# Batched 64×64 matmul restructured: block-diagonal B tiles, new A, B and output layouts, load prefetch, and accumulation in 32-row column groups

A Trainium2 kernel in Tile, reviewed for correctness before it was run.

## The reference

~~~python
import numpy as np
def setup_inputs():
    return {
        "a": np.random.randn(1024, 64, 64).astype(np.float32),
        "b": np.random.randn(1024, 64, 64).astype(np.float32),
    }
def reference(a: np.ndarray, b: np.ndarray) -> np.ndarray:
    return np.matmul(a, b).astype(np.float32)
import numpy as _np_drawn
_drawn = setup_inputs
def setup_inputs():
    _np_drawn.random.seed(54678304)
    return _drawn()
~~~

## The kernel before

This version passed the check below.

~~~python
from contextlib import ExitStack
import concourse.bass as bass
import concourse.tile as tile
from concourse import bass_utils, mybir
from concourse.masks import make_identity
from concourse._compat import with_exitstack
fp32 = mybir.dt.float32
bf16 = mybir.dt.bfloat16
@with_exitstack
def kernel_body(
    ctx: ExitStack,
    tc: tile.TileContext,
    a: bass.AP,
    b: bass.AP,
    out: bass.AP,
):
    nc = tc.nc
    B, M, K = a.shape
    _, _, N = b.shape
    assert (M, K, N) == (64, 64, 64)
    LG = 64 if B % 64 == 0 else B
    CG = 16
    STORE_BF16 = False
    A_BUFS = 3
    SBUF_BUFS = 3
    PSUM_BUFS = 3
    assert B % LG == 0 and LG % CG == 0
    n_lg = B // LG
    n_cg = LG // CG
    P2_LG = LG // 2
    P2_CG = CG // 2
    S4_CG = CG // 4
    a_v = a.rearrange("(g p h) r n -> g h r p n", p=P2_LG, h=2)
    b_v = b.rearrange("(g s h) r n -> g h r s n", s=P2_LG, h=2)
    consts = ctx.enter_context(tc.tile_pool(name="consts", bufs=1))
    a_pool = ctx.enter_context(tc.tile_pool(name="a_pool", bufs=1))
    lg_pool = ctx.enter_context(tc.tile_pool(name="lg", bufs=SBUF_BUFS))
    cg_pool = ctx.enter_context(tc.tile_pool(name="cg", bufs=2 * PSUM_BUFS))
    ps_pool = ctx.enter_context(
        tc.tile_pool(name="ps", bufs=PSUM_BUFS, space=bass.MemoryType.PSUM)
    )
    identity = consts.tile([128, 128], bf16)
    make_identity(nc, identity)
    a_tiles = []
    for ai in range(A_BUFS):
        a_diag = a_pool.tile([128, P2_LG, 128], bf16, name=f"a_diag_{ai}")
        nc.vector.memset(a_diag, 0.0)
        a_tiles.append(a_diag)
    out_dt = bf16 if STORE_BF16 else fp32
    for lg in range(n_lg):
        i0 = lg * LG
        a_sb = a_tiles[lg % A_BUFS]
        for h in range(2):
            nc.gpsimd.dma_start(
                out=a_sb[64 * h : 64 * h + 64, :, 64 * h : 64 * h + 64],
                in_=a_v[lg, h],
            )
        b_sb = lg_pool.tile([128, P2_LG, 64], bf16, name="b_sb")
        for s0 in range(0, P2_LG, P2_LG // 2):
            nc.gpsimd.dma_start(
                out=b_sb[:, s0 : s0 + P2_LG // 2, :],
                in_=b_v[lg, :, :, s0 : s0 + P2_LG // 2, :],
            )
        o_sb = lg_pool.tile([128, LG // 4, 128], out_dt, name="o_sb")
        for cg in range(n_cg):
            p0 = cg * P2_CG
            t_ps = ps_pool.tile([128, P2_CG, 128], bf16, name="t_ps")
            for pp in range(P2_CG):
                nc.tensor.transpose(
                    t_ps[:, pp, :], a_sb[:, p0 + pp, :], identity
                )
            t_sb = cg_pool.tile([128, P2_CG, 128], bf16, name="t_sb")
            nc.vector.tensor_copy(t_sb[:], t_ps[:])
            o_ps = ps_pool.tile([128, S4_CG, 128], fp32, name="o_ps")
            for pp in range(P2_CG):
                p = p0 + pp
                sigma, colp = pp // 2, pp % 2
                orows = slice(64 * colp, 64 * colp + 64)
                stat = t_sb[:, pp, :].rearrange("k (hh mm) -> k hh mm", hh=2)
                for j in range(2):
                    nc.tensor.matmul(
                        o_ps[orows, sigma, 64 * j : 64 * j + 64],
                        stat[:, :, j::2],
                        b_sb[:, p, :],
                        start=True,
                        stop=True,
                    )
            half = S4_CG // 2
            dst = o_sb[:, cg * S4_CG : (cg + 1) * S4_CG, :]
            nc.vector.tensor_copy(dst[:, :half, :], o_ps[:, :half, :])
            nc.scalar.copy(dst[:, half:, :], o_ps[:, half:, :])
        o_dst = out[i0 : i0 + LG].rearrange(
            "(q b4) (t u) c -> b4 t q u c", b4=4, u=2
        )
        if STORE_BF16:
            nc.gpsimd.dma_start(out=o_dst, in_=o_sb[:, :, :])
        else:
            nc.sync.dma_start(out=o_dst, in_=o_sb[:, :, :])
_INS = ['a', 'b']
_OUTS = [((1024, 64, 64), 'float32')]
def kernel(**inputs):
    import numpy as _np
    import concourse.bacc as _bacc
    import concourse.tile as _tile
    from concourse import mybir as _mybir
    from concourse.bass_utils import run_bass_kernel_spmd as _run
    nc = _bacc.Bacc("TRN2", target_bir_lowering=False, num_devices=1)
    arrays, args = {}, []
    for name in _INS:
        a = _np.ascontiguousarray(inputs[name])
        if a.dtype.kind in "iu":
            a = a.astype(_np.int64)
        arrays[f"in_{name}_dram"] = a
        args.append(nc.dram_tensor(f"in_{name}_dram", a.shape, _mybir.dt.from_np(a.dtype), kind="ExternalInput").ap())
    for i, (shape, dtype) in enumerate(_OUTS):
        dt = _mybir.dt.from_np(_np.dtype(dtype))
        args.append(nc.dram_tensor(f"out_{i}_dram", shape, dt, kind="ExternalOutput").ap())
    with _tile.TileContext(nc) as tc:
        kernel_body(tc, *args)
    r = _run(nc, [arrays], core_ids=[0])
    got = tuple(r.results[0][f"out_{i}_dram"] for i in range(len(_OUTS)))
    return got[0]
~~~

## The change

The kernel multiplies 1024 pairs of 64×64 matrices, 64 pairs per trip. Four batches share the 128 contraction rows: B sits block-diagonally in four persistent zeroed bf16 tiles, and A is loaded in long contiguous runs, cast to bf16 and transposed on the PE with even and odd k separated. Each matmul yields 32 output rows for four batches at once, and two matmuls (u = 0, 1) accumulate the full k range in PSUM. Loads run three trips ahead, and all DRAM views give runs of at least 512 bytes.

~~~diff
--- before.py
+++ after.py
@@ -16,87 +16,101 @@
 ):
     nc = tc.nc
     B, M, K = a.shape
     _, _, N = b.shape
-    assert (M, K, N) == (64, 64, 64)
-    LG = 64 if B % 64 == 0 else B
-    CG = 16
-    STORE_BF16 = False
-    A_BUFS = 3
-    SBUF_BUFS = 3
-    PSUM_BUFS = 3
-    assert B % LG == 0 and LG % CG == 0
-    n_lg = B // LG
-    n_cg = LG // CG
-    P2_LG = LG // 2
-    P2_CG = CG // 2
-    S4_CG = CG // 4
-    a_v = a.rearrange("(g p h) r n -> g h r p n", p=P2_LG, h=2)
-    b_v = b.rearrange("(g s h) r n -> g h r s n", s=P2_LG, h=2)
+    assert (M, K, N) == (64, 64, 64) and B % 64 == 0
+    T = 64
+    n_t = B // T
+    AHEAD = 3
+    NB = 4
+    a_v = a.rearrange("(t h g) (mp v) k -> t (g mp) h (v k)", h=4, g=16, v=8)
+    b_v = b.rearrange("(t h g) (kp u) n -> t h kp g (u n)", h=4, g=16, u=2)
+    o_v = out.rearrange("(t hq g4) (mo w) n -> t (g4 mo) hq (w n)", hq=16, g4=4, w=2)
     consts = ctx.enter_context(tc.tile_pool(name="consts", bufs=1))
-    a_pool = ctx.enter_context(tc.tile_pool(name="a_pool", bufs=1))
-    lg_pool = ctx.enter_context(tc.tile_pool(name="lg", bufs=SBUF_BUFS))
-    cg_pool = ctx.enter_context(tc.tile_pool(name="cg", bufs=2 * PSUM_BUFS))
-    ps_pool = ctx.enter_context(
-        tc.tile_pool(name="ps", bufs=PSUM_BUFS, space=bass.MemoryType.PSUM)
+    a_pool = ctx.enter_context(tc.tile_pool(name="a_pool", bufs=NB))
+    at_pool = ctx.enter_context(tc.tile_pool(name="at_pool", bufs=3))
+    o_pool = ctx.enter_context(tc.tile_pool(name="o_pool", bufs=3))
+    t_psum = ctx.enter_context(
+        tc.tile_pool(name="t_psum", bufs=4, space=bass.MemoryType.PSUM)
     )
+    o_psum = ctx.enter_context(
+        tc.tile_pool(name="o_psum", bufs=4, space=bass.MemoryType.PSUM)
+    )
+    b_tiles = []
+    for i in range(NB):
+        b_bd = consts.tile([128, 16, 4, 128], bf16, name=f"b_bd{i}")
+        b_tiles.append(b_bd)
+    a_tiles = {}
+    def load_a(t):
+        a_sb = a_pool.tile([128, 4, 8, 64], fp32, name="a_sb")
+        nc.sync.dma_start(
+            out=a_sb[:].rearrange("p h v k -> p h (v k)"), in_=a_v[t]
+        )
+        a_tiles[t] = a_sb
+    def load_b(t):
+        for h in range(4):
+            nc.gpsimd.dma_start(
+                out=b_tiles[t % NB][32 * h : 32 * h + 32, :, h, :], in_=b_v[t, h]
+            )
+    nc.vector.memset(b_tiles[0][:], 0.0)
+    load_a(0)
+    load_b(0)
     identity = consts.tile([128, 128], bf16)
     make_identity(nc, identity)
-    a_tiles = []
-    for ai in range(A_BUFS):
-        a_diag = a_pool.tile([128, P2_LG, 128], bf16, name=f"a_diag_{ai}")
-        nc.vector.memset(a_diag, 0.0)
-        a_tiles.append(a_diag)
-    out_dt = bf16 if STORE_BF16 else fp32
-    for lg in range(n_lg):
-        i0 = lg * LG
-        a_sb = a_tiles[lg % A_BUFS]
-        for h in range(2):
-            nc.gpsimd.dma_start(
-                out=a_sb[64 * h : 64 * h + 64, :, 64 * h : 64 * h + 64],
-                in_=a_v[lg, h],
-            )
-        b_sb = lg_pool.tile([128, P2_LG, 64], bf16, name="b_sb")
-        for s0 in range(0, P2_LG, P2_LG // 2):
-            nc.gpsimd.dma_start(
-                out=b_sb[:, s0 : s0 + P2_LG // 2, :],
-                in_=b_v[lg, :, :, s0 : s0 + P2_LG // 2, :],
-            )
-        o_sb = lg_pool.tile([128, LG // 4, 128], out_dt, name="o_sb")
-        for cg in range(n_cg):
-            p0 = cg * P2_CG
-            t_ps = ps_pool.tile([128, P2_CG, 128], bf16, name="t_ps")
-            for pp in range(P2_CG):
-                nc.tensor.transpose(
-                    t_ps[:, pp, :], a_sb[:, p0 + pp, :], identity
+    for i in range(1, NB):
+        nc.vector.memset(b_tiles[i][:], 0.0)
+    for t in range(1, AHEAD):
+        load_a(t)
+        load_b(t)
+    for t in range(n_t):
+        if t + AHEAD < n_t:
+            load_a(t + AHEAD)
+            load_b(t + AHEAD)
+        a_sb = a_tiles.pop(t)
+        b_bd = b_tiles[t % NB]
+        a_bf = at_pool.tile([128, 8, 4, 64], bf16, name="a_bf")
+        nc.vector.tensor_copy(
+            a_bf[:], a_sb[:].rearrange("p h v k -> p v h k")
+        )
+        a_cols = a_bf[:].rearrange("p v h k -> p v (h k)")
+        at_sb = at_pool.tile([128, 2, 2, 128, 4], bf16, name="at_sb")
+        for w in range(2):
+            at_ps = t_psum.tile([128, 4, 2, 128], bf16, name="at_ps")
+            for vo in range(4):
+                for u in range(2):
+                    nc.tensor.transpose(
+                        at_ps[:, vo, u, :], a_cols[:, 2 * vo + w, u::2], identity[:]
+                    )
+            for u in range(2):
+                nc.vector.tensor_copy(
+                    at_sb[:, w, u, :, :],
+                    at_ps[:, :, u, :].rearrange("p vo q -> p q vo"),
                 )
-            t_sb = cg_pool.tile([128, P2_CG, 128], bf16, name="t_sb")
-            nc.vector.tensor_copy(t_sb[:], t_ps[:])
-            o_ps = ps_pool.tile([128, S4_CG, 128], fp32, name="o_ps")
-            for pp in range(P2_CG):
-                p = p0 + pp
-                sigma, colp = pp // 2, pp % 2
-                orows = slice(64 * colp, 64 * colp + 64)
-                stat = t_sb[:, pp, :].rearrange("k (hh mm) -> k hh mm", hh=2)
-                for j in range(2):
-                    nc.tensor.matmul(
-                        o_ps[orows, sigma, 64 * j : 64 * j + 64],
-                        stat[:, :, j::2],
-                        b_sb[:, p, :],
-                        start=True,
-                        stop=True,
-                    )
-            half = S4_CG // 2
-            dst = o_sb[:, cg * S4_CG : (cg + 1) * S4_CG, :]
-            nc.vector.tensor_copy(dst[:, :half, :], o_ps[:, :half, :])
-            nc.scalar.copy(dst[:, half:, :], o_ps[:, half:, :])
-        o_dst = out[i0 : i0 + LG].rearrange(
-            "(q b4) (t u) c -> b4 t q u c", b4=4, u=2
+        o_sb = o_pool.tile([128, 4, 4, 2, 64], fp32, name="o_sb")
+        for gq in range(4):
+            o_ps = o_psum.tile([128, 2, 4, 64], fp32, name="o_ps")
+            for w in range(2):
+                for u in range(2):
+                    for g4 in range(4):
+                        g = 4 * gq + g4
+                        nc.tensor.matmul(
+                            o_ps[32 * g4 : 32 * g4 + 32, w, :, :],
+                            at_sb[:, w, u, 8 * g : 8 * g + 8, :].rearrange(
+                                "p mp vo -> p (mp vo)"
+                            ),
+                            b_bd[:, g, :, 64 * u : 64 * u + 64],
+                            start=(u == 0),
+                            stop=(u == 1),
+                        )
+            dst = o_sb[:, :, gq, :, :]
+            src = o_ps[:].rearrange("p w h n -> p h w n")
+            if gq % 2 == 0:
+                nc.scalar.copy(dst, src)
+            else:
+                nc.vector.tensor_copy(dst, src)
+        nc.sync.dma_start(
+            out=o_v[t], in_=o_sb[:].rearrange("p h q w n -> p (h q w n)")
         )
-        if STORE_BF16:
-            nc.gpsimd.dma_start(out=o_dst, in_=o_sb[:, :, :])
-        else:
-            nc.sync.dma_start(out=o_dst, in_=o_sb[:, :, :])
 _INS = ['a', 'b']
 _OUTS = [((1024, 64, 64), 'float32')]
 def kernel(**inputs):
     import numpy as _np
~~~

## The check

The check is the build for the chip, then a run in the instruction-level simulator with its race detector on. The run must end, and the outputs must be finite and agree with the reference within bounds. The ways it can end:

A. it passes
B. a data race: two accesses to the same memory (SBUF, PSUM or DRAM) that nothing orders, a PSUM bank conflict among them
C. a semaphore race: a wait that different increments can meet, or an increment or clear that is not ordered with a wait and can change what the wait sees
D. deadlock or hang: instructions wait on each other for ever, whether the build finds the cycle, the simulator stops, or the run times out
E. NaN or inf turns up in an output or on the way
F. wrong values: finite, but they differ from the reference by more than the check allows
G. a read of memory that was never written or still holds another tile's data, or an access out of bounds
H. the build refuses the kernel: no space, an operand or instruction that the hardware rules do not allow, or a check of the builder such as low-precision accumulation
I. the chip stops the program with an error

## The review, before the run

**Layout.** The input batch is t·64 + h·16 + g. With g = 4·gq + g4, the store view gives t·64 + hq·4 + g4 with hq = 4h + gq, which is the same batch. `o_sb` is ordered h, gq, w, n, so its flattened row matches `hq (w n)`.

For A, partition is 8g + mp and row m = 8mp + v. With v = 2vo + w this is m = 2(4mp + vo) + w, so mo = 4mp + vo. That matches the `(mp vo)` order of the stationary slice and the `(mo w)` split of the output.

The transpose input `a_cols[:, 2 * vo + w, u::2]` has columns h·64 + 2kp + u. The transposed partition is therefore 32h + kp, which is where `load_b` puts kp for block h. The two u terms cover all 64 values of k.

The merged DRAM groups are legal: 8·512 = 4096 for `(g mp)` and 32·128 = 4096 for `(g4 mo)`.

**Store shapes.** `o_v[t]` is [128, 16, 128] and the source is [128, 2048]. The counts are equal and the order is the same. The earlier store also paired unequal shapes, [4, 32, 16, 2, 64] with [128, 16, 128], and passed.

**B tiles.** `nc.vector.memset` covers all four tiles before their first load. Each DMA rewrites only `[32 * h : 32 * h + 32, :, h, :]`, so off-diagonal zeros persist across reuse. Trip t loads tile (t+3)%4, last read by the matmuls of trip t−1. Tile sees those reads on the same tile object and orders the write after them.

**A tiles.** Tiles t to t+3 are live with `bufs=NB` = 4. Tile t+3 takes the slot of t−1, whose only reader is the cast copy of trip t−1. In the code, the store of trip t follows the load for t+3 and precedes the load for t+4. It needs only loads up to t, so there is no cycle.

**Space.** SBUF per partition is B 4·16 KiB, A 4·8 KiB, `a_bf` and `at_sb` 3·(4+4) KiB, and output 3·8 KiB. That is 144 KiB plus the identity, below about 208 KiB. PSUM has `at_ps` at 4·2·128·2 = 2048 bytes and `o_ps` at 2·4·64·4 = 2048 bytes. Four buffers of each take exactly eight banks.

**PSUM accumulation.** Four groups are open together in one bank because the loop runs w, u, g4. Each is in its own quadrant through `o_ps[32 * g4 : 32 * g4 + 32, w, :, :]`. The Trainium skill's page "PSUM — Partial Sum Buffer" makes the clear per bank × quadrant, so a start at g4 = 1 leaves g4 = 0 alone.

Within one quadrant the order is w0u0, w0u1, w1u0, w1u1. The second start clears bits over finished w = 0 data and leaves the data itself. The earlier kernel already read such data safely. All 128 rows and 512 columns are written before evacuation.

**Transposes.** Output and input are both bf16, the output with 128-element contiguous aligned runs. Eight fill one bank and none accumulates. The two DVE copies read after them, and the next w uses another tile.

**Engine rules.** GpSimd issues the casting DMAs, and sync carries fp32 to fp32. GpSimd never touches PSUM. Every copy has at most three free dimensions. Each matmul has 256 output columns and matching (4, 64) shapes.

**Numerics.** Operands are bf16, accumulation is fp32 and k = 64, the same precision as before.

**Least trust.** The g4 = 3 output starts at partition 96 with no explicit tile position. The old kernel used only 0 and 64, so an assertion against 96 would be a build refusal. The skill's page "TensorE: Matmul & The Clock Gate" lists 0/32/64/96 as valid starts and takes the column tile from the output's start partition. M is exactly 32, so the output stays in its quadrant.

Chances: A 78%, B 3%, C 1%, D 2%, E 1%, F 4%, G 2%, H 8%, I 1%.

Forecast: A

## The result

The version passed the check. It also gave the right result on a Trainium2 chip.

## Why

**Result.** The check passed and the chip gave the right values. No variant with a part left out is shown, so each slip below is reasoned from the code and marked not run.

**Accumulation in shared banks.** This is the riskiest place. One `o_ps` tile is one 2 KiB bank (2·4·64·4 bytes) and receives 16 matmuls, eight of them with `start=(u == 0)`. By the Trainium skill's page "PSUM — Partial Sum Buffer", a start clears the written bits over the whole bank, but only in the 32-partition quadrants it writes.

The slice `o_ps[32 * g4 : 32 * g4 + 32, w, :, :]` gives each `g4` its own quadrant, so the four groups open at once do not clear each other. Within a quadrant the loops `for w`, `for u` finish w = 0 before the w = 1 start. That start clears the bits of finished columns and leaves their data in place.

Swapping the w and u loops would break this. The w = 1 start would come between w0u0 and w0u1, and on the chip w0u1 would then overwrite, losing the even-k half of every w = 0 row (not run).

**Index algebra.** Input batch 16h + 4·gq + g4 within a trip equals output batch 4·hq + g4 with hq = 4h + gq, the order of `o_sb`. Input row 8mp + 2vo + w equals 2·(4mp + vo) + w, the order of `(mp vo)` against `(mo w)`.

The transpose of `a_cols[:, 2 * vo + w, u::2]` puts kp of batch block h on partition 32h + kp, where `load_b` writes B. With `at_sb` laid out to match, taking the 32 stationary columns in the order vo, mp would keep the column count and permute output rows (not run). The right output on both runs confirms the algebra as a whole.

**Persistent B tiles.** `b_tiles[i]` are zeroed once, and each later DMA writes only the diagonal blocks `[32 * h : 32 * h + 32, :, h, :]`. The load at the top of trip t fills tile (t + 3) % 4, which is tile (t − 1) % 4. Its last readers, the matmuls of trip t − 1, stand earlier in the code, so the write is ordered after them.

With `AHEAD = 4` and `NB = 4`, the load for t + 4 would stand before the matmuls of trip t on the same tile, and they would read the wrong batches (not run). Without the memsets the off-diagonal blocks would be unwritten memory (not run).

**Rotating slots.** From trip 1 on, `a_sb` for t + 3 is the fifth tile counted from t − 1, over four slots. It waits for the cast of trip t − 1, which is earlier in the code. There are two `at_ps` and four `o_ps` tiles per trip, four slots each. The first `at_ps` that must wait is w = 0 of trip 2, and the first such `o_ps` is gq = 0 of trip 1. In both cases the holder's readers are copies of an earlier trip.

`a_bf`, `at_sb` and `o_sb` have three slots. The fourth tile of each waits on work of three trips before. No holder stands behind its waiter.

**Space.** SBUF comes to 144 KiB per partition plus the identity. PSUM is exactly eight banks, so a fifth buffer in either PSUM pool would not fit (not run).

**Build rules.** The build accepted outputs starting at partitions 32 and 96. It also accepted the store of [128, 2048] into `o_v[t]` of [128, 16, 128]. The casting loads are issued by `nc.gpsimd`, and the plain fp32 ones by `nc.sync`.

**Not settled.** The numeric margin to the bound is not shown, nor is the speed or the order the scheduler finally chose.

## On a chip

A simulator pass alone leaves open whether silicon keeps the written bits per quadrant, which the interleaved `g4` groups need; the skill's page on PSUM reports this as measured on trn2, and the chip run with right values agrees with it. That chip run says nothing shown here about speed or about other input shapes.

## The review in hindsight

The forecast was right. The step that decided it is "Within one quadrant the order is w0u0, w0u1, w1u0, w1u1", together with placing each `g4` in its own quadrant. That closes a place where legal shapes could still lose half of a sum. The row and batch algebra closed another place where legal shapes could give wrong values.

The place named as least trusted, the output at partition 96, was a fair choice. The earlier kernel started only at 0 and 64, and the build then accepted it.

There is one real gap. For PSUM the review counted banks but did not trace reuse of the four `at_ps` and four `o_ps` slots, and it did not trace the three-deep `a_bf`, `at_sb` and `o_sb`. The code closes these, since every holder's readers come before the waiter, but the review did not say so. It also did not state that the B scheme depends on `AHEAD` being smaller than `NB`.

## What to carry to other kernels

When several accumulation groups share a PSUM bank, list the matmuls per quadrant in issue order and check that no start falls between the first and last matmul of another group there. On trn2, groups in different quadrants of one bank are independent, while two groups open at once in one quadrant cannot both begin with a start. For persistent tiles filled ahead of use, compare the prefetch distance with the number of tiles and find the last reader in code order. For a new layout, write the batch and row index from the load view through to the store view, since matching shapes prove little.
